# A change to a kernel

A Trainium2 kernel in raw Bass. Each change is traced through the code before it is run; then its result is given, and at the end why.

## The inputs

From the reference program:

~~~python
D_MODEL = 2048
BATCH = 1
SEQ = 256
DEPTH = 1
GRID_W = 64
CTX_LEN = 256
N_MIXERS = 3
N_MOD = 6
EPS = 1e-6
NEG_INF = -1e30
D_FF = 5632
FFN_CONV = 3
CHUNK = 128
A_WIDTH = 2 * D_MODEL
A_GROUPS = 16
NA_HEADS = 16
NA_HEAD_DIM = D_MODEL // NA_HEADS
NA_KH_MAX = 8
NA_KW = 16
RNN_WIDTH = D_MODEL
RNN_HEADS = 16
RNN_HEAD_DIM = RNN_WIDTH // RNN_HEADS
RNN_CONV = 4
RG_C = 8.0
N_A_LAYERS = (DEPTH + N_MIXERS - 1) // N_MIXERS
N_B_LAYERS = (DEPTH + N_MIXERS - 2) // N_MIXERS
N_C_LAYERS = (DEPTH + N_MIXERS - 3) // N_MIXERS
DEPTH_2 = 2
CHUNK_2 = 64
N_META = 16
ROPE_THETA = 500000.0
NORM_EPS = 1e-5
N_A_LAYERS_2 = DEPTH_2 // 2
N_B_LAYERS_2 = DEPTH_2 - N_A_LAYERS_2
A_HEADS = 8
A_HEAD_DIM = D_MODEL // (2 * A_HEADS)
A_ROT = A_HEAD_DIM // 4
A_QBLOCK = 128
B_HEAD_DIM = 64
B_Q_HEADS = D_MODEL // B_HEAD_DIM
B_KV_HEADS = 4
B_GROUP = B_Q_HEADS // B_KV_HEADS
B_ROT = B_HEAD_DIM // 4
WINDOW = 128
WINDOW_CHUNKS = WINDOW // CHUNK_2
_drawn_inputs = setup_inputs
def setup_inputs(seed=0):
    out = dict(first_inputs(seed))
    for name, value in second_inputs(seed + 1).items():
        if name != "x":
            out[name + "_2"] = value
    return out
def setup_inputs(seed=0):
    import zlib
    import numpy as np
    out = dict(_drawn_inputs(seed))
    spreads = {}
    factors = {'ffn_conv_b': 3.44,
     'a_norm_2': 3.418,
     'a_lambda_q2_2': 3.05,
     'a_subln_2': 6.989,
     'kv_norm_2': 8.0,
     'b_norm_2': 8.0,
     'b_sinks_2': 8.0,
     'final_norm_2': 2.751}
    for name, (base, spread) in spreads.items():
        noise = np.random.default_rng([zlib.crc32(name.encode()), seed]).standard_normal(out[name].shape)
        drawn = base * np.exp(spread * noise) if base else spread * noise
        out[name] = jnp.asarray(drawn.astype(out[name].dtype))
    for name, factor in factors.items():
        out[name] = (out[name] * factor).astype(out[name].dtype)
    return out
~~~

## The kernel

This version passes the check below. Parts that the changes do not touch are left out, as marked.

~~~python
from contextlib import ExitStack
import concourse.bass as bass
from concourse import mybir
F32 = mybir.dt.float32
F32R = mybir.dt.float32r
ALU = mybir.AluOpType
ACT = mybir.ActivationFunctionType
AX = mybir.AxisListType
P = 128
D = 2048
T = 256
NM = 16
L = T + NM
KT = D // P
# ... lines 15 to 19 left out
AH = 128
BH = 64
NEG = -1e30
BLK = ((0, 128), (128, 16), (144, 128))
# ... lines 24 to 38 left out
G_BG = G_B + 4
G_BOUT = G_BG + 4
ITEMS = 24
ITEM_AT = (3, 7, 11, 15, 19, 23)
ROPE_AT = (9, 13, 16, 20)
QUAD_AT = tuple(12 + 3 * n for n in range(16))
Q_TURN_AT = (10, 20, 29, 38)
TURN_BANK = (2, 3, 4)
PE_MOD = ((6,), (3,), (3,), (3,))
S_ORDER = ((3, 0, 1, 2),) * 4
LATE_LO = (0, 1, 2, 4)
S_UNITS = 8
def first_unit(u):
    g, i, half = u // S_UNITS, u % S_UNITS // 2, u % 2
    return S_ORDER[g][i], 4 * g + 2 * half
def mod_adds(g, d):
    return sum(2 for i in range(4) for e in range(8) if e not in PE_MOD[i] and (i, e) <= (g, d))
MOD_RING = 5
def last_in_slot(s):
    return max(t for t in range(32) if t % MOD_RING == s) - 24
def ada2_landed(k):
    return 32 * len(range(k % 4, 32, MOD_RING)) + 16 * (k // 4 + 1)
def mod_slot(g, d):
# ... lines 62 to 69 stand in the diff
def scored(t):
    return [n for n, a in enumerate(QUAD_AT) if t == a + 4 - (a % 8 == 7 and a > 32)]
def due(t, step, items=True, before=True):
    out = []
    for i, a in enumerate(ITEM_AT):
# ... lines 75 to 79 left out
KB = 1024
# ... lines 81 to 83 left out
O_V = BASE + 98 * KB
O_W = BASE + 130 * KB
O_ACC = BASE + 164 * KB
O_H = BASE + 180 * KB
O_ADA = BASE + 196 * KB
O_S = BASE + 204 * KB
# ... lines 90 to 118 left out
def token_cols(x, c0):
    return x[:, c0:c0 + 2 * (P + NM)].rearrange("p (b q) -> p b q", q=P + NM)[:, :, 0:P]
# ... lines 121 to 123 left out
    def __init__(self, eng, sem, base=0):
        self.eng, self.sem, self.base, self.n = eng, sem, base, 0
# ... lines 126 to 131 left out
def program(nc, a, out):
    with ExitStack() as ctx:
        sems = {}
        def sem(name):
            if name not in sems:
                sems[name] = ctx.enter_context(nc.semaphore(name))
            return sems[name]
# ... lines 139 to 160 left out
        part3 = [place(f"part3{i}", [P, 2, 512], x) for i, x in enumerate((O_H, O_H + 4 * KB, O_H + 12 * KB))]
# ... lines 162 to 166 left out
        acc = place("acc", [P, 2, D], O_ACC)
# ... lines 168 to 210 left out
        jb = place("jb", [P, 512], O_V + 16 * KB)
# ... lines 212 to 240 left out
        ones = place("ones", [P, P], O_S + 512)
        cols = place("cols", [P, 114], O_S + 1024)
        mcol = place("mcol", [P, 4, KT], O_S + 1536)
        acol = place("acol", [P, KT], O_S + 1792)
# ... lines 245 to 258 left out
        bcol = place("bcol", [P, 2, KT], O_S + 2752)
        msum = place("msum", [P, 8], O_S + 2880)
        ps = ctx.enter_context(nc.psum_tensor("ps", [P, 8, 512], F32))
# ... lines 262 to 265 left out
        mod_added, mod_turned = sem("mod_added"), sem("start_turned")
# ... lines 267 to 278 left out
        def _(sp):
            def slab(G, q, w, k, col):
                if not isinstance(G, int) or G > 0:
                    sp.wait_ge(lo_ready, units_before(G) - 8 + 2 * q + 2)
                dst = raw[:, q].rearrange("p u k n -> p (u k) n")
                sp.dma_start(dst, tiles(w)[k][:, :, bass.ds(col, 512)]).then_inc(ld[q], 16)
# ... lines 285 to 287 left out
            sp.dma_start(crows[:, :], a["c"][0].rearrange("(r q) -> r q", q=P)).then_inc(sem("c_loaded"), 16)
            sp.dma_start(h[:, :, :], a["x"][0].rearrange("(b p) n -> p b n", p=P)).then_inc(sem("x_loaded"), 16)
            for g in range(4):
                for d in range(8):
                    t = 8 * g + d
                    if t == 4:
                        sp.wait_ge(sem("ss_n1"), 2)
# ... lines 295 to 301 stand in the diff
                    for i in range(2):
                        sp.dma_start(mod_slots[mod_slot(g, d)][:, i], src[:, i, :, g * 512:g * 512 + 512])\
                          .then_inc(mod_loaded[mod_slot(g, d)], 16)
                for i, c in enumerate(S_ORDER[g]):
                    n = 4 * g + i
                    slab(G_IN + n // 4, n % 4, w_in, g, c * 512 + GW)
            k = 0
            for n in range(16):
                slab(G_IN + 4 + n // 4, n % 4, w_in, n % 4, n // 4 * 512 + (4 * 512 + GW))
                while k < 16 * (n + 1) // 16:
                    if k >= 4:
                        sp.wait_ge(mod_added, mod_adds(3, 7) + k - 3)
                    elif last_in_slot(k) in PE_MOD[3]:
                        sp.wait_ge(mod_turned, mod_columns(3))
                    else:
                        sp.wait_ge(mod_added, mod_adds(3, last_in_slot(k)))
                    sp.dma_start(ada2[:, k % 4], ada_w[k * P:k * P + P, 2 * D:3 * D]).then_inc(mod_loaded[k % 4], 16)
                    k += 1
            with sp.Fori(0, 8) as c:
                chunk(G_IN + 8 + c, w_in, 0, c * 512)
            with sp.Fori(0, 4) as n:
                for half in range(2):
                    chunk(G_OUT + 2 * n + half, w_out, 4 * half, n * 512)
            for (f0, nf), (gu, gd) in zip(FPARTS, G_FFN):
                with sp.Fori(0, nf) as f:
                    chunk(gu + 2 * f, w_up, 0, f * 512 + f0 * 512)
                    chunk(gu + 2 * f + 1, w_up, 0, f * 512 + (FF + f0 * 512))
                if nf == 4:
                    with sp.Fori(0, 4) as n:
# ... lines 331 to 334 left out
            with sp.Fori(0, 4) as j:
                for i in range(3):
                    chunk(G_A + 3 * j + i, w_a, 0, j * 512 + i * D)
            with sp.Fori(0, 4) as j:
                chunk(G_GATE + j, w_a, 0, j * 512 + 3 * D)
            with sp.Fori(0, 4) as j:
                chunk(G_AOUT + j, w_ao, 0, j * 512)
            chunk(G_KV, w_kv, 0, 0)
            with sp.Fori(0, 4) as j:
                chunk(G_B + j, w_b, 0, j * 512)
            with sp.Fori(0, 4) as j:
                chunk(G_BG + j, w_b, 0, j * 512 + D)
            with sp.Fori(0, 4) as j:
                chunk(G_BOUT + j, w_bo, 0, j * 512)
            for b in range(2):
                sp.wait_ge(sem("result_ready"), 2 * b + 2)
                sp.dma_start(out[0, b * P:(b + 1) * P, :], h[:, b, :]).then_inc(sem("stored"), 16)
            sp.wait_ge(sem("stored"), 32)
        @block.gpsimd
        def _(pool):
            pool.memset(ident[:, :], 0.0).then_inc(sem("pool_own"), 1)
            pool.memset(ones[:, :], 1.0).then_inc(sem("const_ready"), 1)
# ... lines 357 to 367 left out
            def stream_ada(j, k0, start=0, end=KT):
                for first, loop in (((0, False), (1, True)) if k0 == 0 and start == 0 else ((start, True),)):
                    def two(k):
                        for half in range(2):
                            if loop:
                                pool.wait_ge(ada_step, 2 * k + 2 * k0 - 1 + half)
                            src = ada_w[bass.ds(k * P, P), j * D + half * 1024:j * D + half * 1024 + 1024]
                            pool.dma_start(ada[:, half], src).then_inc(al[half], 16)
# ... lines 376 to 387 left out
            pool.wait_ge(mod_turned, mod_columns(3))
            pool.wait_ge(sem("nl"), 16)
            acc_start(2, acc[:, 0], 0)
            acc_start(3, acc[:, 1], 1)
# ... lines 392 to 399 left out
            acc_start(5, acc[:, 1], 3)
# ... lines 401 to 410 left out
            own = Own(pool, sem("pool_own"), 2)
            rf = st[:, 28:30]
            own(pool.tensor_tensor(st[:, 44:46], rf, rf, ALU.mult))
            own(pool.tensor_tensor(st[:, 32:34], st[:, 32:34], st[:, 44:46], ALU.mult))
            own(pool.tensor_scalar(st[:, 32:35], st[:, 32:35], 1.0 / D, EPS2, ALU.mult, ALU.add))
            own(pool.tensor_tensor(st[:, 36:39], st[:, 32:35], neghalf[:, 0:3], ALU.pow))
            own(pool.tensor_tensor(st[:, 36:38], st[:, 36:38], rf, ALU.mult))
# ... lines 418 to 427 left out
            for e in range(2):
                for half in range(2):
                    pool.dma_start(kd[64 * half:64 * half + 64, e:4:2, :],
# ... lines 431 to 447 left out
        def _(act):
# ... lines 449 to 456 left out
            def sums(name, srcs, cin):
# ... lines 458 to 463 left out
            def part(name, n, srcs, i, col=64, toks=(0, 1, 2)):
                nb = len(srcs)
                for b, src in enumerate(srcs):
# ... lines 467 to 473 left out
                    junk_out = jf[0:w, None, :] if name == "f" else jb[0:w, None, :] if name == "b" else ps[0:w, 7:8, :]
# ... lines 475 to 477 left out
            def n2_high(t):
                for k in n2_at(t):
                    act.wait_ge(sem("n2_scaled"), k + 2)
                    act.activation(xth[:, k, :], nrm[:, k, :], ACT.Identity, bias=mcol[:, 2, k:k + 1])\
# ... lines 482 to 501 left out
            def part_out(g, part, used):
                act.wait_ge(unit_used, used)
                for tok in range(2):
                    act.activation(part[g][:, tok], ps[:, 6 + tok, :], ACT.Copy).then_inc(sem("part_copied"), 1)
# ... lines 506 to 517 left out
            def v_chunk(c, par, first=False):
                for r in range(8):
# ... lines 520 to 524 left out
                    if first and r == 6:
                        v_out(3, 0, whole=part3[0], added=3)
                    cast(G_IN + c, r)
                    if first and r == 1:
                        v_out(1, 1, 30)
            def ws_load(c):
                load(wsr[:, :, :], a["a_w_s"][0].rearrange("g p q -> p g q")[:, bass.ds(c * 2, 2), :], "ws_loaded")
            def gv_load(c):
                load(gvb[:, :], a["a_g_v"][0:1, bass.ds(c * 512, 512)].broadcast_to([P, 512]), "gv_loaded")
# ... lines 534 to 540 stand in the diff
                        cast(G_IN + u // 8, u % 8, u < 4)
                    if i == 5 and g < 3:
                        part_out(g, part3, 8 * g + 2)
                    for k in (4 * g + 2 * i, 4 * g + 2 * i + 1) if i < 2 else ():
                        if k > 3:
# ... lines 546 to 551 stand in the diff
                        act.activation(xth[:, k, :], n1t[:, k, :], ACT.Identity, bias=mcol[:, 0, k:k + 1],
                                       scale=acol[:, k:k + 1]).then_inc(sem("nh"), 1)
            v_out(0, 0, 28)
            v_chunk(4, 0, True)
            ws_load(0)
            gv_load(0)
# ... lines 558 to 571 left out
            def u_chunk(c, par, first=False, last=False):
                for r in range(8):
                    if r == 3:
                        if first:
                            v_out(7, 1)
                            act.wait_ge(sem("mod_spread"), 4)
                            for n in range(4):
                                act.activation(acc[:, 0, n * 512:n * 512 + 512], ps[:, 4 + n, :], ACT.Copy)\
# ... lines 580 to 585 left out
                    if r == 6:
# ... lines 587 to 591 left out
                        if not last:
# ... lines 593 to 602 left out
            u_chunk(7, 1, last=True)
# ... lines 604 to 639 left out
            def low_out(x, bank, lsem):
                act.activation(x[:, :, :], ps[:, bank:bank + 4, T:2 * T], ACT.Copy).then_inc(sem(lsem), 1)
# ... lines 642 to 670 left out
            for p, ((f0, nf), (gu, gd)) in enumerate(zip(FPARTS, G_FFN)):
# ... lines 672 to 699 left out
                for t in range(8 * nf):
# ... lines 701 to 718 left out
                    if p == 0 and t == 10:
                        act.wait_ge(sem("mod_spread"), 8)
                        for n in range(4):
                            act.activation(acc[:, 0, n * 512:n * 512 + 512], ps[:, 4 + n, :], ACT.Copy)\
# ... lines 723 to 809 left out
            for t in range(8, 40):
# ... lines 811 to 816 left out
                for k in B_IN_AT.get(t, ()):
                    act.wait_ge(sem("nt"), TILES0["b"] + k // 4 * 4 + 4)
                    act.activation(xmh[:, k, :], ps[:, 4 + k % 4, 0:L], ACT.Copy, scale=cols[:, 64 + k:65 + k])\
# ... lines 820 to 858 left out
            for t in range(72):
                for k in B_AGAIN_AT.get(t, ()):
                    act.wait_ge(sem("nt"), TILES0["again"] + k // 2 * 2 + 2)
                    act.activation(token_cols(xmh_, k * L),
                                   ps[:, 6 + k // 2 % 2, k % 2 * T:k % 2 * T + T].rearrange("p (b q) -> p b q", q=P),
                                   ACT.Copy, scale=cols[:, 80 + k:81 + k]).then_inc(sem("nh"), 1)
# ... lines 865 to 871 left out
                if t == 7:
                    act.wait_ge(sem("kv_turned"), 2)
                    for b, (c0, w) in enumerate(BLK):
                        bank, col = ((1, 0), (1, 256), (0, 0))[b]
                        r = B_SCALE[b]
                        cp = act.activation(vb[0:w, b, :], ps[0:w, bank, col:col + 256], ACT.Copy, scale=st[0:w, r:r + 1])
# ... lines 878 to 922 left out
        def _(dve):
# ... lines 924 to 927 left out
            def ada_add(k, kt, half, dst):
                dve.wait_ge(al[half], k * 16 + 16)
                if not isinstance(k, int) or k:
                    dve.wait_ge(ada_step, k * 2 + (half - 1))
                y = dst[:, half * 1024:half * 1024 + 1024]
                dve.scalar_tensor_tensor(out=y, in0=ada[:, half], scalar=ccol[:, bass.ds(kt, 1)], in1=y,
                                         op0=ALU.mult, op1=ALU.add).then_inc(ada_step, 1)
            def total(name, outs, col=64, end=None):
                nb = outs.shape[1]
                dve.wait_ge(sem("part"), PART_AT[name] + 4 * nb if end is None else end)
                dve.tensor_reduce(outs, st[:, col:col + 4 * nb].rearrange("p (n b) -> p b n", b=nb), AX.X,
# ... lines 939 to 944 left out
            def n2_scale(k):
                dve.wait_ge(sem("turned_copied"), k // 2 + 17)
                dve.scalar_tensor_tensor(out=nrm[:, k, :], in0=nrm[:, k, :], scalar=acol[:, k:k + 1], in1=ps[:, 6, 0:T],
                                         op0=ALU.mult, op1=ALU.mult).then_inc(sem("n2_scaled"), 1)
            def n2_low(k):
                dve.wait_ge(sem("nh"), TILES0["n2"] + k + 1)
                dve.scalar_tensor_tensor(out=xtl[:, k, :], in0=nrm[:, k, :], scalar=mcol[:, 2, k:k + 1],
                                         in1=xth[:, k, :].bitcast(F32), op0=ALU.add, op1=ALU.subtract)\
                   .then_inc(sem("nl"), 1)
# ... lines 954 to 961 left out
            own = Own(dve, sem("dve_own"))
            def mod_group(g, between):
                n = 0
                for d in range(8):
                    if d in PE_MOD[g]:
                        continue
                    dve.wait_ge(mod_loaded[mod_slot(g, d)], mod_landed(g, d))
                    for i in range(2):
                        y = acc[:, :, g * 512:g * 512 + 512]
                        k = 2 * d + i
                        if n == 0:
                            dve.tensor_scalar(y, mod_slots[mod_slot(g, d)][:, i], ccol[:, k:k + 1], None, ALU.mult).then_inc(mod_added, 1)
                        else:
                            dve.wait_ge(mod_added, mod_adds(g, d) - 2 + i)
                            dve.scalar_tensor_tensor(out=y, in0=mod_slots[mod_slot(g, d)][:, i], scalar=ccol[:, k:k + 1], in1=y,
# ... lines 977 to 990 stand in the diff
                    if g == 0 and d == 1:
                        dve.wait_ge(sem("rs"), RS_AT["n1"])
                        for i in range(2):
                            dd = dve.tensor_scalar(dg1[:, i, :], ident[:, :], st[:, 4 + i:5 + i], None, ALU.mult)
                        dd.then_inc(sem("dg"), 1)
                    for i, x in enumerate(LATE_LO):
                        if g and d == x:
                            u = S_UNITS * (g - 1) + 4 + i
# ... lines 999 to 1005 left out
            def add_last(part, n, used):
                dve.wait_ge(unit_used, used)
                dve.wait_ge(sem("part_added"), n - 1)
                dve.tensor_tensor(part[0][:, :, :], part[0][:, :, :], ps[:, 6:8, :], ALU.add).then_inc(sem("part_added"), 1)
            dve.wait_ge(sem("start_copied"), 1)
            dve.wait_ge(sem("const_ready"), 3)
            for g in range(4):
                mod_group(g, mod_between(g))
                if g == 0:
                    dve.wait_ge(sem("start_turned"), 2)
                    own(dve.tensor_copy(bcol[:, :, :].rearrange("p j k -> p (j k)"), ps[:, 0, 130:162]))
                    own(dve.tensor_copy(fcol[:, :], ps[:, 0, 114:130]))
                    own(dve.tensor_copy(cols[:, :], ps[:, 0, 0:114]))
# ... lines 1019 to 1032 stand in the diff
                            own(dve.tensor_scalar(n1full[:, k % 4, :], n1t[:, k, :], acol[:, k:k + 1], mcol[:, 0, k:k + 1],
                                                  ALU.mult, ALU.add))
# ... lines 1035 to 1040 stand in the diff
                dve.wait_ge(mod_loaded[k % 4], ada2_landed(k))
                if k:
                    dve.wait_ge(mod_added, mod_adds(3, 7) + k)
                dve.scalar_tensor_tensor(out=acc[:, 0], in0=ada2[:, k % 4], scalar=ccol[:, k:k + 1], in1=acc[:, 0],
                                         op0=ALU.mult, op1=ALU.add).then_inc(mod_added, 1)
            dve.wait_ge(sem("acc_started"), 16)
# ... lines 1047 to 1053 left out
            def u_mix(c):
                for tok in range(2):
# ... lines 1056 to 1061 left out
                    for g in range(2):
                        ins = dve.scalar_tensor_tensor(
                            out=us[:, tok, g * 256:g * 256 + 256], in0=utmp[:, g * 256:g * 256 + 256],
                            scalar=cols[:, bass.ds(c * 2 + (C_BS + g), 1)], in1=ut[:, tok, g * 256:g * 256 + 256],
# ... lines 1066 to 1075 left out
            def u_chunk(c, first=False):
                for r in range(8):
                    if first and r == 4:
                        dve.wait_ge(sem("ssv"), 16)
                        dve.tensor_reduce(st[:, 8:10], st[:, 64:80].rearrange("p (c t) -> p t c", t=2), AX.X,
# ... lines 1081 to 1086 left out
                    if r % 2 == 0:
                        ada_add(c * 2 + r // 4, c * 2 + r // 4, r // 2 % 2, acc[:, 1])
# ... lines 1089 to 1103 left out
            for n in range(4):
                for t in range(16):
# ... lines 1106 to 1109 left out
                    if n == 0 and t == 12:
                        dve.wait_ge(sem("mred"), 1)
                        dve.tensor_reduce(mcol[:, 2], ps[:, 4:8, :].rearrange("p b (k q) -> p (b k) q", q=P), AX.X,
# ... lines 1113 to 1117 left out
                    if n == 3 and t == 15:
                        dve.wait_ge(sem("mred"), 2)
                        own(dve.tensor_reduce(mcol[:, 3], ps[:, 4:8, :].rearrange("p b (k q) -> p (b k) q", q=P), AX.X,
                                              ALU.add))
                        dve.scalar_tensor_tensor(out=acol[:, :], in0=mcol[:, 3], scalar=1.0, in1=cols[:, C_G1],
                                                 op0=ALU.add, op1=ALU.mult).then_inc(sem("n2_scaled"), 1)
                    if n and t == 3:
# ... lines 1125 to 1128 left out
                        residual(n - 1, (n - 1) % 2, acc[:, 0], "resid", 0)
# ... lines 1130 to 1137 left out
                    if n == 3 and t in ADA5_OUT_AT:
                        i = ADA5_OUT_AT.index(t)
                        ada_add(32 + i // 2, i // 2, i % 2, acc[:, 1])
# ... lines 1141 to 1144 left out
            own(dve.tensor_reduce(sq, st[:, 64:70].rearrange("p (n b) -> p b n", b=2), AX.X, ALU.add))
            own(dve.tensor_scalar(sq, sq, 1.0 / D, EPS1, ALU.mult, ALU.add))
            dve.wait_ge(unit_used, units_before(G_OUT + 8))
            residual(3, 1, acc[:, 0], "resid", 0)
# ... lines 1149 to 1157 left out
            def summed(x, bank, lsem, F, done):
                dve.wait_ge(sem(lsem), F + 1)
                dve.tensor_tensor(x[:, :, :], x[:, :, :], ps[:, bank:bank + 4, 0:T], ALU.add).then_inc(sem(done), 1)
# ... lines 1161 to 1187 left out
            def a_in(t):
# ... lines 1189 to 1195 left out
                                             op0=ALU.mult, op1=ALU.subtract).then_inc(sem("nl"), 1)
                if t == 13:
                    dve.wait_ge(sem("meta_turned"), 1)
                    dve.tensor_tensor(mt[:, :, :], ps[:, 7, 0:KT * NM].rearrange("p (k q) -> p k q", q=NM),
                                      cols[:, C_AN].unsqueeze(2).broadcast_to([P, KT, NM]), ALU.mult)\
# ... lines 1201 to 1205 left out
            for p, ((f0, nf), (gu, gd)) in enumerate(zip(FPARTS, G_FFN)):
                def pair(f, first=False):
                    F = f + f0
                    for t in range(16):
                        if first and p and t == 3:
                            dve.wait_ge(unit_used, units_before(gu))
                            residual(3, 1, acc[:, 0], "resid_f", 8 * (p - 1))
# ... lines 1213 to 1226 left out
                        if p == 0 and first and t in ADA5_FIRST_AT:
                            i = ADA5_FIRST_AT.index(t) + 8
                            ada_add(32 + i // 2, i // 2, i % 2, acc[:, 1])
                        if p == 0 and not first and t in ADA5_AT:
                            i = ADA5_AT.index(t)
                            ada_add(f * 3 + (35 + i // 2), f * 3 + (3 + i // 2), i % 2, acc[:, 1])
# ... lines 1233 to 1235 left out
                for t in range(8 * nf):
                    n, r = t // (2 * nf), t % (2 * nf)
                    if p == 0 and t < 2:
                        ada_add(47, 15, t, acc[:, 1])
# ... lines 1240 to 1245 left out
                    if n and r == 3:
# ... lines 1247 to 1249 left out
                        residual(n - 1, (n - 1) % 2, acc[:, 0], "resid_f", 8 * p)
# ... lines 1251 to 1255 left out
            def a_setup(t):
                if t == 3:
                    dve.wait_ge(unit_used, units_before(G_A))
                    residual(3, 1, acc[:, 0], "resid_f", 16)
                if t == 5:
                    own(dve.memset(maskA[:, :, :], 0.0))
                    for p0, p1, c0, c1, b in ((0, 64, 64, 128, 0), (0, 64, 208, L, 1)):
                        own(dve.memset(maskA[p0:p1, b, c0:c1], NEG))
                if t == 7:
                    dve.wait_ge(sem("table_loaded"), 144)
                    for i in range(2):
                        own(dve.tensor_tensor(lamv[0:1, 4, :], lamv[0:1, 2 * i, :], lamv[0:1, 2 * i + 1, :], ALU.mult))
                        own(dve.tensor_reduce(st[0:1, 114 + i:115 + i], lamv[0:1, 4, :], AX.X, ALU.add))
                    dve.tensor_scalar(st[:, 112:114], cols[:, C_SUB:C_SUB + 2], 0.4, None, ALU.mult)\
# ... lines 1270 to 1272 left out
                if t == 11:
# ... lines 1274 to 1276 left out
                    own(dve.tensor_tensor(st[0:1, 118:119], st[0:1, 117:118], st[0:1, 116:117], ALU.subtract))
# ... lines 1278 to 1282 left out
                if t == 18:
                    dve.wait_ge(sem("factors_spread"), 1)
                    own(dve.tensor_copy(st[:, 111:112], ps[:, 7, 0:1]))
                    dve.tensor_copy(st[:, 119:120], st[:, 111:112]).then_inc(sem("lam_read"), 1)
                    own(dve.tensor_copy(rb_a[:, :], ps[:, 5, 0:L]))
# ... lines 1288 to 1308 left out
            def item_dve(t, j, items=True, before=True):
# ... lines 1310 to 1332 left out
                for i, back in due(t, 10, items, before):
                    c0, w = BLK[i % 3]
                    dve.wait_ge(sem("a_oturned"), (j - back) * 6 + (i + 1))
                    for d in range(2):
                        dve.tensor_scalar(ot[:, bass.ds((j - back) * 4 + (2 * (i // 3) + d), 1), c0:c0 + w],
# ... lines 1338 to 1391 left out
            def y_add(j):
                dve.wait_ge(sem("y_turned"), j + 1)
                for b, (c0, w) in enumerate(BLK):
# ... lines 1395 to 1398 left out
            for t in range(8, 40):
                if t in Y_ADD_AT:
                    y_add(Y_ADD_AT.index(t))
                for k in B_IN_AT.get(t, ()):
                    dve.wait_ge(sem("nh"), TILES0["b"] + k + 1)
                    dve.scalar_tensor_tensor(out=xml[:, k, :], in0=ps[:, 4 + k % 4, 0:L], scalar=cols[:, 64 + k:65 + k],
                                             in1=xmh[:, k, :].bitcast(F32), op0=ALU.mult, op1=ALU.subtract)\
                       .then_inc(sem("nl"), 1)
                if t == 33:
                    own4(dve.memset(maskB[:, :, :], 0.0))
                    for p0, p1, c0, c1, b in ((0, 64, 64, 128, 0), (0, 64, 208, L, 1), (64, 128, 0, 64, 1)):
                        own4(dve.memset(maskB[p0:p1, b, c0:c1], NEG))
# ... lines 1411 to 1427 left out
            def quad_scores(t):
                for n in scored(t):
                    j, tok, half = n // 4, n // 2 % 2, n % 2
# ... lines 1431 to 1433 left out
                    h0 = j * 8 + 4 * half
# ... lines 1435 to 1440 left out
            def quad_rest(t):
                for n in quads(t, 8):
                    j, tok, half = n // 4, n // 2 % 2, n % 2
                    dve.wait_ge(sem("b_pv"), n + 1)
                    k = 4 * j + 2 * half
# ... lines 1446 to 1496 left out
            for t in range(72):
                for k in B_AGAIN_AT.get(t, ()):
                    dve.wait_ge(sem("nh"), TILES0["again"] + k // 2 * 2 + 2)
                    dve.scalar_tensor_tensor(
                        out=token_cols(xml_, k * L),
                        in0=ps[:, 6 + k // 2 % 2, k % 2 * T:k % 2 * T + T].rearrange("p (b q) -> p b q", q=P),
                        scalar=cols[:, 80 + k:81 + k], in1=token_cols(xmh_, k * L).bitcast(F32),
                        op0=ALU.mult, op1=ALU.subtract).then_inc(sem("nl"), 1)
# ... lines 1505 to 1540 left out
            for b in range(2):
# ... lines 1542 to 1550 left out
                own(dve.tensor_reduce(st[:, 56 + b:57 + b], st[:, 64 + b:72:2], AX.X, ALU.add))
                if b:
                    own(dve.tensor_scalar(st[:, 57:58], st[:, 57:58], 1.0 / D, EPS2, ALU.mult, ALU.add))
# ... lines 1554 to 1561 left out
        def _(pe):
            def tok_unit(G, r, xh, xl, k0, bank, first, last, chunk=None, step=P, tile=None):
                pe.wait_ge(lo_ready, units_before(G) + (r + 1))
                def product(tok, i):
                    xs = [x[:, k0 + i, tok * step:tok * step + P] for x in (xh, xl)]
                    for n, (x, w) in enumerate(((0, whi), (0, wlo), (1, whi))):
                        mm = pe.matmul(ps[:, bank + tok, :], xs[x], w[:, r % 4, i, :],
                                       start=first and i == 0 and n == 0, stop=last and i == 1 and n == 2)
# ... lines 1570 to 1572 left out
                        pe.wait_ge(sem("nl"), tile + i + 1)
                        for tok in range(2):
                            mm = product(tok, i)
                else:
                    for tok in range(2):
# ... lines 1578 to 1581 left out
                        if last and tok == 0 and chunk is not None:
                            mm.then_inc(sem("pair_done"), 1)
                mm.then_inc(unit_used, 1)
            def halves(G, rs, xh, xl, k0, bank, last):
                for tok in range(2):
                    for r in rs:
                        if tok == 0:
                            pe.wait_ge(lo_ready, units_before(G) + (r + 1))
                        for i in range(2):
                            xs = [x[:, k0 + 2 * r + i, tok * P:tok * P + P] for x in (xh, xl)]
                            for n, (x, w) in enumerate(((0, whi), (0, wlo), (1, whi))):
                                mm = pe.matmul(ps[:, bank + tok, :], xs[x], w[:, r % 4, i, :],
                                               start=False, stop=r == last and i == 1 and n == 2)
# ... lines 1595 to 1598 left out
            def chan_unit(G, r, xh, xl, n_tok, bank, first, last, chunk=None, counted=False, resid=None):
                pe.wait_ge(lo_ready, units_before(G) + (r + 1))
                for c in range(4):
# ... lines 1602 to 1605 left out
                    for i in range(2):
                        ws = [w[:, r % 4, i, c * P:c * P + P] for w in (whi, wlo)]
                        for n, (w, x) in enumerate(((0, xh), (0, xl), (1, xh))):
                            mm = pe.matmul(ps[:, bank + c, 0:n_tok], ws[w], x[:, 2 * r + i, 0:n_tok],
                                           start=first and i == 0 and n == 0, stop=last and i == 1 and n == 2)
                    if last and c < 3 and counted:
                        mm.then_inc(bank_done, 1)
                mm.then_inc(unit_used, 1)
            def up_unit(G, r, bank, first, last, resid=None):
                pe.wait_ge(lo_ready, units_before(G) + (r + 1))
                for c in range(4):
                    if first and resid is not None and c > 1:
                        pe.wait_ge(sem("resid_f"), resid + (c - 3))
                    both = ps[:, bank + c, :].rearrange("p (b q) -> p b q", q=T)
                    for i in range(2):
                        k = 2 * r + i
                        pe.matmul(both, whi[:, r % 4, i, c * P:c * P + P], xt_[:, :, k * T:k * T + T],
                                  start=first and i == 0, stop=last and i == 1, skip_group_check=True)
                        mm = pe.matmul(ps[:, bank + c, 0:T], wlo[:, r % 4, i, c * P:c * P + P], xth[:, k, :],
                                       start=False, stop=last and i == 1, skip_group_check=True)
                mm.then_inc(unit_used, 1)
            def keep_warm(bank, n):
                for _ in range(n):
                    pe.transpose(ps[:, bank, 384:512], ident[:, :], ident[:, :])
            def mod_column(g, d):
                bank, s = 6 + g % 2, PE_MOD[g].index(d)
                pe.wait_ge(mod_loaded[mod_slot(g, d)], mod_landed(g, d))
                for jb in range(8):
                    for i in range(2):
                        k = 2 * d + i
                        mm = pe.matmul(ps[:, bank, 8 * s + jb:8 * s + jb + 1],
                                       mod_slots[mod_slot(g, d)][:, i, jb // 4, jb % 4 * P:jb % 4 * P + P], ccol[:, k:k + 1],
# ... lines 1638 to 1650 stand in the diff
                mm.then_inc(sem("mred"), 1)
            def row_all(slot, done):
                for n in range(4):
                    pe.matmul(ps[:, 4 + n, :], ones[:, :], acc[:, slot, n * 512:n * 512 + 512],
                              start=True, stop=True).then_inc(sem(done), 1)
# ... lines 1656 to 1666 left out
                mm.then_inc(sem("nt"), 1)
            pe.wait_ge(sem("start_copied"), 1)
            pe.wait_ge(sem("rows_loaded"), 16 * 10)
            pe.transpose(ps[:, 0, 0:96], rows[0:96, 0, :], ident[0:96, 0:96])
            pe.transpose(ps[:, 0, 96:162], rows[0:66, 1, :], ident[0:66, 0:66]).then_inc(sem("start_turned"), 1)
# ... lines 1672 to 1679 stand in the diff
                for u in range(S_UNITS * g, S_UNITS * g + S_UNITS):
                    c, k = first_unit(u)
                    tok_unit(G_IN + u // 8, u % 8, xth, xtl, k, 2 * min(c, 3), k % 4 == 0 if c > 2 else k == 0,
                             k % 4 == 2 if c > 2 else k == 14, tile=k if u < S_UNITS * g + 2 else None)
                    if u == S_UNITS * g + 4 and g < 3:
                        pe.wait_ge(sem("part_copied"), 2 * (g + 1))
                        mod_column(g + 1, 3)
            def v_chunk(c, par, ready):
                pe.wait_ge(sem("v_ready"), ready)
                for r in range(8):
                    tok_unit(G_IN + c, r, xth, xtl, 2 * r, 2 * par, r == 0, r == 7)
            v_chunk(4, 0, 2)
            v_chunk(5, 1, 4)
# ... lines 1693 to 1738 left out
            for n in range(4):
# ... lines 1740 to 1745 left out
                for t in range(16):
# ... lines 1747 to 1749 left out
                    if n == 0 and t == 8:
                        pe.wait_ge(ada_step, 32)
                        pe.wait_ge(sem("usl_ready"), 16)
                        turned_sums(acc[:, 1])
# ... lines 1754 to 1778 left out
            for b in range(2):
                keep_warm(0, (8, 3)[b])
# ... lines 1781 to 1785 left out
            keep_warm(0, 14)
# ... lines 1787 to 1790 left out
            keep_warm(0, 20)
            def turned_a(t):
                if t in A_TURN_AT:
# ... lines 1794 to 1796 left out
                        pe.wait_ge(sem("nl"), TILES0["a"] + k - 2)
                    for src, c0 in ((h[:, 0], 0), (h[:, 1], P + NM)):
                        mm = pe.transpose(ps[:, 4 + k % 3, c0:c0 + P], src[:, k * P:k * P + P], ident[:, :])
# ... lines 1800 to 1815 left out
                            pe.wait_ge(sem("nl"), TILES0["n2"] + 2 * r + 2)
# ... lines 1817 to 1844 left out
            def item_pe(t, j, items=True, before=True):
# ... lines 1846 to 1870 left out
                if items and t == 1:
# ... lines 1872 to 1876 left out
                    for b, (c0, w) in enumerate(BLK):
                        for i in range(4):
                            mm = pe.transpose(ps[0:w, 4 + b, i * P:i * P + P], qs[:, i, c0:c0 + w], ident[:, :])
                    mm.then_inc(sem("v_turned"), 1)
                for i, back in due(t, 0, items, before):
                    c0, pair, (k0, nk) = BLK[i % 3][0], i // 3, ITEM_KEYS[i % 3]
# ... lines 1883 to 1885 left out
                    for e in range(2):
                        mm = pe.matmul(ps[:, 4 + e, 0:nk], qt[:, 2 * pair + e, c0:c0 + P],
                                       kt_[:, 2 * pair + e, k0:k0 + nk], start=True, stop=True)
                    mm.then_inc(sem("a_scores"), 1)
            def heads(j, items=True, before=True):
                for t in range(24):
# ... lines 1892 to 1895 left out
                        pe.wait_ge(sem("nl"), TILES0["a"] + 2 * t + 2)
                    if not items and t == 14:
                        pe.wait_ge(sem("lam_sum"), 2)
                        pe.matmul(ps[:, 7, 0:1], ones[0:1, :], st[0:1, 119:120], start=True, stop=True)
                        pe.wait_ge(sem("dg"), DG_AT["a"])
                        for d, (c0, w) in enumerate(BLK):
                            mm = pe.matmul(ps[:, 5, c0:c0 + w], ones[0:w, :], dg[0:w, d, 0:w], start=True, stop=True)
# ... lines 1903 to 1923 left out
            def y_turn(j):
# ... lines 1925 to 1927 left out
                for b, (c0, w) in enumerate(BLK):
                    for i in range(4):
                        mm = pe.transpose(ps[0:w, 4 + b, i * P:i * P + P], yt[:, i, c0:c0 + w], ident[:, :])
                mm.then_inc(sem("y_turned"), 1)
            def turn_again(t):
                if 0 <= t + 3 < 8:
                    r = t + 3
                    pe.wait_ge(sem("nl"), TILES0["again"])
                    if r > 1:
                        pe.wait_ge(sem("nl"), TILES0["again"] + 2 * r - 2)
                    for k in (2 * r, 2 * r + 1):
                        for b in range(2):
                            c0 = k % 2 * T + b * P
                            mm = pe.transpose(ps[:, 6 + r % 2, c0:c0 + P], h[:, b, k * P:k * P + P], ident[:, :])
                    mm.then_inc(sem("nt"), 2)
            for t in range(8, 40):
                if t in Y_TURN_AT:
                    j = Y_TURN_AT.index(t)
                    pe.wait_ge(sem("nl"), TILES0["b"] + 4 * j)
                    y_turn(j)
                if t in B_TURN_AT:
                    j = B_TURN_AT.index(t)
                    pe.wait_ge(sem("y_added"), 3 * j + 3)
                    pe.wait_ge(sem("nl"), TILES0["b"] + 4 * j)
                    for k in range(4 * j, 4 * j + 4):
                        for src, c0, w in ((h[:, 0], 0, P), (hm[:, :], P, NM), (h[:, 1], P + NM, P)):
                            mm = pe.transpose(ps[:, 4 + k % 4, c0:c0 + w], src[0:w, k * P:k * P + P], ident[0:w, 0:w])
# ... lines 1955 to 1958 left out
                    pe.wait_ge(sem("nl"), TILES0["b"] + 2 * (t - 32) + 2)
                    turn_again(t - 40)
                    chan_unit(G_KV, t - 32, xmh, xml, L, 0, t == 32, t == 39, 20)
            def spread_factors():
                pe.wait_ge(sem("kk_raw"), 1)
                pe.wait_ge(sem("dg"), DG_AT["b"])
                for d, (c0, w) in enumerate(BLK):
                    mm = pe.matmul(ps[:, 0, c0:c0 + w], ones[0:w, :], dg[0:w, d, 0:w], start=True, stop=True)
                mm.then_inc(sem("factors_spread"), 1)
            def kv_turn():
# ... lines 1969 to 1974 left out
                for b, (c0, w) in enumerate(BLK):
                    bank, col = ((1, 0), (1, 256), (0, 0))[b]
                    for i in range(2):
                        mm = pe.transpose(ps[0:w, bank, col + i * P:col + i * P + P], kk[:, 2 + i, c0:c0 + w], ident[:, :])
                mm.then_inc(sem("kv_turned"), 1)
            def quad_pe(t):
# ... lines 1981 to 2009 left out
                for n in quads(t, 0):
                    j, tok, half = n // 4, n // 2 % 2, n % 2
                    nk = (144, L)[tok]
                    pe.wait_ge(sem("qtb_ready"), len([x for x in Q_TURN_AT if x < t]))
                    for i in range(4):
                        p0 = 64 * (i % 2)
                        mm = pe.matmul(ps[:, 4 + i, 0:nk], qtb[p0:p0 + 64, j, 2 * half + i // 2, tok * P:tok * P + P],
# ... lines 2017 to 2041 left out
                    pe.wait_ge(sem("nl"), TILES0["again"] + 2 * t + 2)
# ... lines 2043 to 2076 left out
def rope_constants():
# ... lines 2078 to 2084 left out
    half = AH // 8
    out["tab_a"] = np.stack([np.concatenate([np.cos(ang)] * 2), np.concatenate([-np.sin(ang), np.sin(ang)])], 1)
    ang = angles(BH // 4)
    half = BH // 8
# ... lines 2089 to 2091 left out
    for h0 in (0, BH):
        tab[h0:h0 + 2 * half, 0] = np.concatenate([np.cos(ang)] * 2)
        tab[h0:h0 + 2 * half, 1] = np.concatenate([-np.sin(ang), np.sin(ang)])
        rot[h0:h0 + 2 * half, h0:h0 + 2 * half] = np.roll(np.eye(2 * half), half, 1)
    out["tab_b"], out["rot_b"] = tab, rot
    tabq = np.zeros((P, 2, 2, 2 * half))
    for i, b in enumerate(XB):
        c0 = BLK[b][0]
# ... lines 2100 to 2116 left out
~~~

## The check

Each version is built for the chip and then run in the instruction-level simulator with its race detector on. The run must end, and the outputs must be finite and agree with the reference within bounds. A version can fail by a data race, a semaphore race, a deadlock, NaN or inf, wrong values, a read of memory that it has not written, or a refusal by the build. The simulator fills memory that was never written with NaN and refuses most reads of bytes that still belong to an earlier tile.

## Change 1, to the kernel above

~~~diff
--- before.py
+++ after.py
@@ -62,8 +62,8 @@
     return (8 * g + d) % MOD_RING
 def mod_landed(g, d):
     return 32 * ((8 * g + d) // MOD_RING + 1)
-def mod_columns(g, last=True):
-    return 2 * g + 3 + last
+def mod_columns(g, last=2):
+    return 3 * g + 3 + last
 HALVES = list(range(16, 32)) + list(range(16))
 def quads(t, step):
     return [n for n, a in enumerate(QUAD_AT) if a + step == t]
@@ -295,7 +295,7 @@
                     if t >= MOD_RING:
                         g0, d0 = (t - MOD_RING) // 8, (t - MOD_RING) % 8
                         if d0 in PE_MOD[g0]:
-                            sp.wait_ge(mod_turned, mod_columns(g0, False))
+                            sp.wait_ge(mod_turned, mod_columns(g0, 0))
                         else:
                             sp.wait_ge(mod_added, mod_adds(g0, d0))
                     src = ada_w[d * 256:d * 256 + 256, 0:2 * D].rearrange("(k p) (j n) -> p k j n", p=P, j=2)
@@ -534,7 +534,7 @@
             for g in range(4):
                 for u in (8 * g, 8 * g + 1):
                     cast(G_IN + u // 8, u % 8, g == 0)
-                act.wait_ge(sem("gain_n1"), g + 1)
+                act.wait_ge(sem("gain_n1"), 2 * g + 1)
                 for i in range(8):
                     u = 8 * g + i
                     if i > 1:
@@ -546,6 +546,8 @@
                             act.wait_ge(sem("nl"), k - 3)
                         elif k % 2 == 0:
                             act.wait_ge(sem("start_copied"), k // 2 + 2)
+                        if i:
+                            act.wait_ge(sem("gain_n1"), 2 * g + 2)
                         if i:
                             act.activation(n1full[:, k % 4, :], n1t[:, k, :], ACT.Identity, bias=mcol[:, 0, k:k + 1],
                                            scale=acol[:, k:k + 1])
@@ -977,14 +979,18 @@
                                                      op0=ALU.mult, op1=ALU.add).then_inc(mod_added, 1)
                         n += 1
                     between(d)
-            def mod_gain(g):
-                n = len(PE_MOD[g]) + 1
-                dve.wait_ge(mod_turned, mod_columns(g))
-                own(dve.tensor_reduce(msum[:, :], ps[:, 6 + g % 2, 0:8 * n].rearrange("p (s m) -> p m s", m=8), AX.X, ALU.add))
-                own(dve.tensor_tensor(mcol[:, 0:2, 4 * g:4 * g + 4], msum[:, :].rearrange("p (j b) -> p j b", b=4),
-                                      bcol[:, :, 4 * g:4 * g + 4], ALU.add))
-                dve.scalar_tensor_tensor(out=acol[:, 4 * g:4 * g + 4], in0=mcol[:, 1, 4 * g:4 * g + 4], scalar=1.0,
-                                         in1=cols[:, 16 + 4 * g:20 + 4 * g], op0=ALU.add, op1=ALU.mult)\
+            def mod_gain(g, half):
+                k = 4 * g + 2 * half
+                dve.wait_ge(mod_turned, mod_columns(g, 1 + half))
+                if half == 0:
+                    sums = ps[:, 6 + g % 2, 0:16].rearrange("p (s j b) -> p j b s", s=2, j=2)[:, :, 0:2, :]
+                else:
+                    sums = ps[:, 6:8, 0:8].rearrange("p s (j b) -> p j b s", j=2)[:, :, 2:4, :]
+                m = msum[:, 0:4].rearrange("p (j b) -> p j b", b=2)
+                own(dve.tensor_reduce(m, sums, AX.X, ALU.add))
+                own(dve.tensor_tensor(mcol[:, 0:2, k:k + 2], m, bcol[:, :, k:k + 2], ALU.add))
+                dve.scalar_tensor_tensor(out=acol[:, k:k + 2], in0=mcol[:, 1, k:k + 2], scalar=1.0,
+                                         in1=cols[:, 16 + k:18 + k], op0=ALU.add, op1=ALU.mult)\
                    .then_inc(sem("gain_n1"), 1)
             def mod_between(g):
                 def between(d):
@@ -1019,14 +1025,14 @@
                     dve.tensor_tensor(again[:, :], fcol[:, :], cols[:, C_AN], ALU.mult).then_inc(sem("cols_ready"), 1)
                 for u in (S_UNITS * g, S_UNITS * g + 1):
                     lo(G_IN + u // 8, u % 8)
-                mod_gain(g)
+                mod_gain(g, 0)
                 for i in range(4 if g < 3 else S_UNITS):
                     u = S_UNITS * g + i
                     if g == 3 and i == 4:
                         add_parts(part3, 1)
                         add_last(part3, 3, S_UNITS * 3 + 2)
                     if i == 0:
-                        dve.wait_ge(sem("gain_n1"), g + 1)
+                        dve.wait_ge(sem("gain_n1"), 2 * g + 1)
                         dve.wait_ge(sem("start_copied"), 2 * g + 2)
                     for k in (4 * g + 2 * i, 4 * g + 2 * i + 1) if i < 2 else ():
                         if i == 0:
@@ -1035,6 +1041,8 @@
                         dve.wait_ge(sem("nh"), k + 1)
                         dve.tensor_tensor(xtl[:, k, :], n1full[:, k % 4, :], xth[:, k, :].bitcast(F32), ALU.subtract)\
                            .then_inc(sem("nl"), 1)
+                    if i == 0:
+                        mod_gain(g, 1)
                     if i > 1:
                         lo(G_IN + u // 8, u % 8)
             def add2(k):
@@ -1638,13 +1646,14 @@
                                        start=i == 0, stop=i == 1)
                 mm.then_inc(mod_turned, 1)
             def mod_last(g):
-                bank, s = 6 + g % 2, len(PE_MOD[g])
                 pe.wait_ge(mod_added, mod_adds(g, 7))
-                for jb in range(8):
-                    c0 = g * 512 + jb % 4 * P
-                    mm = pe.matmul(ps[:, bank, 8 * s + jb:8 * s + jb + 1], acc[:, jb // 4, c0:c0 + P], ones[:, 0:1],
-                                   start=True, stop=True)
-                mm.then_inc(mod_turned, 1)
+                for half in range(2):
+                    for j in range(2):
+                        for i in range(2 * half, 2 * half + 2):
+                            c0 = g * 512 + i * P
+                            y = ps[:, 6 + (g + half) % 2, 8 * (1 - half) + 4 * j + i:8 * (1 - half) + 4 * j + i + 1]
+                            mm = pe.matmul(y, acc[:, j, c0:c0 + P], ones[:, 0:1], start=True, stop=True)
+                    mm.then_inc(mod_turned, 1)
             def turned_sums(src):
                 for b in range(KT):
                     mm = pe.transpose(ps[:, 4 + b // 4, b % 4 * P:b % 4 * P + P], src[:, b * P:b * P + P], ident[:, :])
@@ -1672,8 +1681,6 @@
             mod_column(0, 6)
             for g in range(4):
                 mod_last(g)
-                if g:
-                    keep_warm(6 + (g + 1) % 2, 8)
                 if g == 0:
                     pe.wait_ge(sem("start_copied"), 9)
                     pe.wait_ge(sem("cols_ready"), 1)
~~~

### Trace

1. Hunks in order.
 - `mod_columns`: formula `3 * g + 3 + last`, default 2, over semaphore `mod_turned`.
 - SP: the wait for a PE-consumed slot becomes `mod_columns(g0, 0)`.
 - ACT: the first `gain_n1` wait becomes `2 * g + 1`, and a new wait for `2 * g + 2` is added where `i` is nonzero.
 - DVE `mod_gain(g, half)`: reads PSUM banks 6 and 7, writes `msum[:, 0:4]`, two columns of each of `mcol` rows 0 and 1 and two of `acol`.
 - DVE group loop: `mod_gain(g, 0)` comes first and `mod_gain(g, 1)` at the end of the `i == 0` work.
 - PE `mod_last`: two halves, one bank each, two `mod_turned` increments.
 - PE: the `keep_warm` transposes are dropped.

2. `mod_turned` (named `start_turned`). The early transposes bring it to 2, since DVE waits for 2 before copying the columns. `mod_column(0, 6)` makes 3, and `mod_last(0)` makes 4 and 5. `mod_column(1, 3)`, at unit 4 of group 0, makes 6, and `mod_last(1)` makes 7 and 8. The formula gives 3, 4, 5 for g = 0 and 6, 7, 8 for g = 1. At g = 3 it ends at 14, the default that Pool and SP ask for in `mod_columns(3)`. The increments all come from PE, whose matmuls the Trainium skill's TensorE page says complete in program order. The counts agree.

3. `gain_n1`. DVE increments it twice per group, so half 0 gives 2g+1 and half 1 gives 2g+2. ACT needs 2g+1 for tiles 4g and 4g+1 (`i == 0`) and 2g+2 for tiles 4g+2 and 4g+3 (`i == 1`). DVE's own `i == 0` wait for 2g+1 precedes its use of `acol` in `n1full`. For g = 0 these are 1 and 2, for g = 3 they are 7 and 8. Could ACT and DVE block each other? DVE in the `i == 0` pass waits for `nh` 4g+1 and 4g+2, which ACT yields after 2g+1 only. DVE then runs `mod_gain(g, 1)`, needing only PE's `mod_last(g)`, which is issued before PE's first unit of the group. No cycle appears here.

4. Index arithmetic of `mod_last`. Half 0, g = 0: bank 6, columns 8 + 4j + i with i = 0, 1, so 8, 9, 12, 13. Half 1: bank 7, columns 4j + i with i = 2, 3, so 2, 3, 6, 7. For g = 1 the banks swap. `mod_column(g, ...)` fills columns 0 to 7 of bank 6 + g%2. The half 0 view splits 16 columns as (s j b) = (2, 2, 4) and takes b = 0, 1: columns 0, 1, 4, 5 plus 8, 9, 12, 13. The half 1 view takes columns 2, 3, 6, 7 of both banks and sums over the bank axis. Each sum is the right pair. Both views reduce the innermost axis into a 2 by 2 output, matching `m`. A single PSUM input on VectorE is legal.

5. Do the `start=True` matmuls of half 0 spoil the column sums? By the skill's PSUM page a first matmul clears bits over the bank, not data, and nothing accumulates on columns 0 to 7 afterwards. They stay. Half 0's read by DVE is of bank 6 + g%2 while PE may be writing half 1 in the other bank, so that pair does not collide.

6. Is half 1's target bank free? For g ≥ 1, PE waited for `part_copied` at `2 * g` before `mod_column(g, 3)`, so ACT's copies out of banks 6 and 7 are finished. For g = 0, ACT's square junk may go to bank 7. `mod_adds(0, 7)` counts DVE adds issued after DVE's `RS_AT["n1"]` wait at d = 1; the lines tying that wait to the squares are left out, so this is not taken further.

7. Who writes banks 6 and 7 after `mod_last(g)`? The next PE work is the unit loop. `S_ORDER[g]` is (3, 0, 1, 2), so `first_unit(8 * g)` gives c = 3, k = 4g. The call passes bank `2 * min(c, 3)` = 6 and `first` true because k % 4 == 0. `product` writes `ps[:, bank + tok, :]`, all 512 columns of bank 6 for tok 0 and bank 7 for tok 1. Those are exactly the banks that `mod_gain(g, 1)` reads.

8. What holds that unit back? It waits for `lo_ready` at r + 1, which DVE gives through `lo(...)` before `mod_gain(g, 0)`. With `tile=k` it then waits for `pe.wait_ge(sem("nl"), tile + i + 1)`, so `nl` ≥ 4g+1 for i = 0. At g = 0 there are also `start_copied` 9 and `cols_ready` 1, and the `cols_ready` increment stands before the `mod_gain` calls. None of these is an event of `mod_gain(g, 1)`. Three left-out lines in `tok_unit` lie between the end of `product` and the `nl` wait, where a return, a test of `tile` and the loop over `i` fit.

9. Formerly the whole gain was computed before any tile of the group. `nl` 4g+1 then implied that the reduce had finished reading PSUM. Now DVE's order is: `mod_gain(g, 0)`; `xtl` for tile 4g with `nl` → 4g+1; a wait for `nh` ≥ 4g+2; `xtl` for tile 4g+1 with `nl` → 4g+2; and only then `mod_gain(g, 1)`.

10. By hand for g = 0. `mod_turned` reaches 5. DVE finishes half 0 and subtracts tile 0, so `nl` = 1. PE passes its wait and issues the first `start` matmul into bank 6, then bank 7. Meanwhile DVE does tile 1 and then `tensor_reduce` over `ps[:, 6:8, 0:8]`. Its only PSUM wait, `mod_turned` ≥ 5, was met long ago and says nothing about the unit. Nothing orders PE's write with DVE's read. The same recurs at g = 1, 2 and 3.

11. Does something later force PE to wait for half 1? The unit's second trip needs `nl` 4g+2, still before half 1. Of the group's tiles, 4g+2 and 4g+3, fed after ACT's 2g+2 wait, depend on it, and they belong to the next c = 3 unit. The first unit has by then overwritten columns 0 to 511 of both banks. On a likely schedule the sums are replaced by partial products, which would also make values wrong. By the skill's PSUM page, TensorE writing a bank and quadrant while VectorE reads it is a collision.

12. Remaining places. `msum` is reused by half 1 after the `own` operations of half 0, on the same engine. `mcol` and `acol` writes are disjoint columns per half. Dropping `keep_warm` removes no wait. SP's release of the PE slot at `mod_columns(g0, 0)` counts the column's increment, as before.

13. Weighing: the counts, indices and legality hold. The one fault is step 10, an unordered write of banks 6 and 7 by the first c = 3 unit against the half 1 read. It exists on every schedule and is met in group 0, before wrong sums could reach the output. The forecast is a data race on PSUM.

Verdict before the run: it fails with a data race (chance of passing: 4 in 100).

### Result

The version failed with a data race.

~~~text
PsumBankConflict: PSUM bank conflict (core 0): DVE READ(ps) and the earlier PE WRITE(ps) both use PSUM bank 6, partitions 0-31, and nothing orders them: the earlier instruction is PE instruction #60 and engine DVE is only synchronized with PE instructions through #59.
Prior Instruction I-9355 :  PE Matmult wait:S[nl]>=1 out=[dt.float32@ps_set+3072:[[4096, 128], [1, 512]]] in=[dt.float32r@whi_57_set:[[4096, 128], [1, 512]], dt.float32r@xt__59_set:[[8704, 128], [1, 128]]] start_tensor_calc=True stop_tensor_calc=False tile_size=(128, 128) tile_position=(0, 0) 
Current Instruction I-5182 : DVE TensorReduce wait:S[start_turned]>=5 out=[dt.float32@msum_168_set:[[8, 128], [1, 4]]] in=[dt.float32@ps_set+3074:[[4096, 128], [4, 2], [1, 2], [512, 2]]] op=AluOpType.add axis=AxisListType.X  update:S[dve_own]++1
~~~

## Trying a fix

Steps 7 to 10 found this fault. PE instruction #60 is the first c = 3 unit, released by `nl` >= 1. The DVE `TensorReduce` waiting for `start_turned` >= 5 is `mod_gain(0, 1)`, issued too late. Its reduce must precede `nl` 4g+1.

~~~diff
--- before.py
+++ after.py
@@ -1035,4 +1035,5 @@
                         dve.wait_ge(sem("gain_n1"), 2 * g + 1)
                         dve.wait_ge(sem("start_copied"), 2 * g + 2)
+                        mod_gain(g, 1)
                     for k in (4 * g + 2 * i, 4 * g + 2 * i + 1) if i < 2 else ():
                         if i == 0:
@@ -1042,6 +1043,4 @@
                         dve.tensor_tensor(xtl[:, k, :], n1full[:, k % 4, :], xth[:, k, :].bitcast(F32), ALU.subtract)\
                            .then_inc(sem("nl"), 1)
-                    if i == 0:
-                        mod_gain(g, 1)
                     if i > 1:
                         lo(G_IN + u // 8, u % 8)
~~~

The half 1 reduce now finishes before the first `xtl` raises `nl` to 4g+1, so PE cannot overwrite banks 6 and 7 under it in any group. ACT still starts two tiles after half 0, and no count changes. `mcol` and `acol` are now written while ACT reads, but in disjoint columns. No wait cycle appears, because PE issues both halves before the unit. The hidden `Own` lines and a masked later fault remain the risk. Chance of passing: 87 in 100.

The patched version passed the check.

The pass confirms that half 1's read of both banks, placed before the group's first `nl` increment, cures the race. "Its reduce must precede `nl` 4g+1" is too strong: a PE wait for `gain_n1` 2g+2 before unit 8g would also order the pair. ACT's early start after half 0 is kept; given up is DVE's and PE's work on tiles 4g and 4g+1 before half 1. The patched version was not run on a chip.

## Why change 1 failed

The deciding rule is that TensorE and VectorE may not use one PSUM bank and quadrant unordered; it stands in the message and in the Trainium skill's PSUM page. Before the change the whole reduce preceded the group's first `nl` increment, so PE's wait for that increment protected the banks. A run of the failing version on a chip could be harmed: that page reports collision errors and wrong reads, and the sums could be overwritten (not run).

The trace in hindsight. The forecast before the first run was right, and steps 7 to 10 decided it. Step 2 inferred the starting value 2 from DVE's wait, since one of the two increments is left out; the message fits it, since DVE's wait for 5 leaves it synchronized with PE through #59, the instruction just before the unit's first matmul. Step 8 guessed at three left-out lines of `tok_unit`; the printed wait settles that the first matmul waits for nothing later. Step 6 left open whether ACT's junk could still use bank 7 in group 0; the patched version passed with those lines unchanged, so the check found no conflict there.

To carry over. When a PSUM reduction is split so that its first half releases work early, check which bank that released matmul writes and whether the second half still reads there, with a wait that covers the later read.
